# A change to a kernel

A Trainium2 kernel in Tile. Each change is traced through the code before it is run; then its result is given, and at the end why.

## The inputs

From the reference program:

~~~python
D_MODEL = 1024
BATCH = 1
SEQ = 256
DEPTH = 2
GRID_W = 64
CTX_LEN = 256
ROPE_THETA = 10000.0
NORM_EPS = 1e-6
SUBLN_EPS = 1e-5
LN_EPS = 1e-5
Q_BLOCK = 128
A_GROUPS = 8
A_WIDTH = D_MODEL // 2
A_GROUP_DIM = A_WIDTH // A_GROUPS
A_CHUNK = 128
B_HEADS = 4
B_HEAD_DIM = 64
B_V_DIM = 2 * B_HEAD_DIM
B_WIDTH = B_HEADS * B_V_DIM
B_QK = B_HEADS * 2 * B_HEAD_DIM
EVEN_IN = 3 * A_WIDTH + 2 * B_QK + 2 * B_WIDTH
EVEN_MIX = A_WIDTH + B_WIDTH
EVEN_SPLITS = (A_WIDTH, 2 * A_WIDTH, 3 * A_WIDTH, 3 * A_WIDTH + B_QK,
               3 * A_WIDTH + 2 * B_QK, 3 * A_WIDTH + 2 * B_QK + B_WIDTH)
C_HEADS = 8
C_NOPE = 128
C_ROPE = 64
C_V = 128
C_Q_RANK = 256
C_KV_RANK = 128
C_WIDTH = C_HEADS * C_V
ODD_IN = C_Q_RANK + C_KV_RANK + C_ROPE + C_WIDTH
ODD_SPLITS = (C_Q_RANK, C_Q_RANK + C_KV_RANK, C_Q_RANK + C_KV_RANK + C_ROPE)
N_EVEN = (DEPTH + 1) // 2
N_ODD = DEPTH // 2
F32 = jnp.float32
HEAD_DIM = 64
HEADS_A = 8
HEADS_B = 8
HEADS_C = 8
WIDTH = HEADS_A * HEAD_DIM
def setup_inputs(seed=0):
    out = dict(first_inputs(seed))
    for name, value in second_inputs(seed + 1).items():
        if name != "x":
            out[name + "_2"] = value
    return out
def setup_inputs(seed=0):
    import zlib
    import numpy as np
    out = dict(_drawn_inputs(seed))
    spreads = {}
    factors = {'norm_w': 8.0,
     'ada_b': 5.768,
     'a_bs': 8.0,
     'a_ln_w': 8.0,
     'a_ln_b': 8.0,
     'b_lq1': 8.0,
     'b_lk1': 4.053,
     'b_lq2': 189.136,
     'b_lk2': 8.0,
     'b_subln_w': 8.0,
     'c_q_norm_w': 8.0,
     'c_wq_b': 2.697,
     'c_kv_norm_w': 8.0,
     'final_w': 2.702,
     'norm_gain_2': 4.118,
     'forget_bias_2': 2.866}
    for name, (base, spread) in spreads.items():
        noise = np.random.default_rng([zlib.crc32(name.encode()), seed]).standard_normal(out[name].shape)
        drawn = base * np.exp(spread * noise) if base else spread * noise
        out[name] = __import__('jax').numpy.asarray(drawn.astype(out[name].dtype))
    for name, factor in factors.items():
        out[name] = (out[name] * factor).astype(out[name].dtype)
    return out
~~~

## The kernel

This version passes the check below. Parts that the changes do not touch are left out, as marked.

~~~python
import math
from collections import deque
from contextlib import ExitStack
import numpy as np
import concourse.bass as bass
import concourse.tile as tile
from concourse import mybir
from concourse._compat import with_exitstack
import concourse._compat as _compat
def _warn_once_fixed(msg, *args, **kwargs):
    kwargs.pop("level", None)
    pass
_compat.warn_once_per_call_stack = _warn_once_fixed
_compat.log.warn_once_per_call_stack = _warn_once_fixed
try:
    import concourse.bass as _b
    _b.log.warn_once_per_call_stack = _warn_once_fixed
except Exception:
    pass
FT = mybir.dt.float32
FR = mybir.dt.float32r
AF = mybir.ActivationFunctionType
OP = mybir.AluOpType
AX = mybir.AxisListType
D = 1024
S = 256
NT = S // 128
KD = D // 128
BIG = 1e30
LOW = -2e38
GONE = -3e38
TOPK = 64
def _units(w):
    k, n = w.shape
    return w.reshape(k // 256, 2, 128, n // 512, 512).transpose(3, 0, 2, 1, 4).reshape(n // 512, k // 256, 128, 1024)
def _unit1(w):
    k, n = w.shape
    return w.reshape(k // 256, 2, 128, n).transpose(0, 2, 1, 3).reshape(k // 256, 128, 2 * n)
def _fcol(v):
    return v.reshape(-1, 128).T
def _consts():
# ... lines 42 to 58 left out
    def tok(t):
        return t.reshape(NT, 128, -1).transpose(1, 0, 2).reshape(128, -1)
    big = np.concatenate([np.eye(128, dtype=f32), cmask, ctri, up, tok(cosl), tok(sinl), tok(cos2), tok(sin2)], axis=1)
    sel = np.tile(np.eye(2, dtype=f32), (2, 1))
    return big, sel
def _layout(i):
    i = {k: np.asarray(v) for k, v in i.items()}
    o = {}
    o["x"] = i["x"][0].reshape(NT, 128, D)
    o["ctx"] = i["ctx"][0].reshape(NT, 128, D)
    o["cc"] = np.stack([_fcol(i["c"][0]), _fcol(i["c_ctx"])], axis=2)
    o["cols"] = np.concatenate([_fcol(i["norm_w"][0]), _fcol(i["norm_w"][1]), _fcol(i["ada_b"][0]), _fcol(i["ada_b"][1]),
# ... lines 71 to 81 left out
    o["fb"] = i["forget_bias_2"]
    o["ew_out"] = _units(i["even_w_out"][0])
    ow = i["odd_w_in"][0]
    o["ow_in"] = _unit1(ow[:, :448])
    o["ow_z"] = _units(ow[:, 448:])
    wq = i["c_wq_b"][0].reshape(256, 8, 192)
    o["wq"] = _units(np.concatenate([wq[:, :, :128].reshape(256, 1024), wq[:, :, 128:].reshape(256, 512)], axis=1))
# ... lines 89 to 100 left out
def kernel_body(ctx: ExitStack, tc: tile.TileContext, A, out):
    nc = tc.nc
    v_, s_, g_, pe = nc.vector, nc.scalar, nc.gpsimd, nc.tensor
    def pool(name, bufs, space=None):
        kw = {"space": space} if space is not None else {}
        return ctx.enter_context(tc.tile_pool(name=name, bufs=bufs, **kw))
# ... lines 107 to 117 left out
    NHL = 12
    nbuf = {"t1": 6, "t2": 7, "t4": 4, "t8": 8, "a4": 2}
    def T(tag, shape, name="t", dt=FT):
        return (e8 if tag == "t8" else wk).tile(shape, dt, tag=tag, bufs=nbuf[tag], name=name)
    def bc(ap, shape):
        return ap.to_broadcast(shape)
    def tt(eng, o, a, b, op):
        eng.tensor_tensor(o, a, b, op=op)
    def split(src, shape, hi, lo):
        s_.copy(hi, src)
        tt(v_, lo, src, hi.bitcast(FT), OP.subtract)
    def load_unit(ap, n=1024, lo_eng=None, parts=2):
        raw = wp.tile([128, 1024], FT, tag="raw", bufs=4)
        nc.sync.dma_start(raw[:, :n], ap)
        out = []
        m = n // parts
        for c in range(parts):
            hi = wp.tile([128, 512], FR, tag="hi", bufs=NHL, name="hi")
            lo = wp.tile([128, 512], FR, tag="lo", bufs=NHL, name="lo")
            src = raw[:, c * m:(c + 1) * m]
            s_.copy(hi[:, :m], src)
            tt((lo_eng or (v_, v_))[c], lo[:, :m], src, hi[:, :m].bitcast(FT), OP.subtract)
            out.append((hi, lo))
        return out
# ... lines 142 to 144 left out
    AHEAD = 4
    def stage(loads, fn, r=None):
        main.append((loads, fn, r))
    def pump(n=None):
        if n is None:
# ... lines 150 to 162 left out
    def later(fn):
        deferred.append(fn)
    def flush():
        while deferred:
            deferred.pop(0)()
    def drain():
        flush()
        while bg:
            pump(1)
    def run_main(pre=()):
        pre = list(pre)
        for i, (loads, fn, r) in enumerate(main):
            units = pre + [ld() for ld in loads[len(pre):]]
            pre = [ld() for ld in main[i + 1][0][:AHEAD]] if i + 1 < len(main) else []
            if r is not None:
                rate[:2] = r if isinstance(r, tuple) else (r, 1)
            fn(units)
    def loads(ap, n=1024, g=0):
        e = [[(g_ if (2 * u + c) % 4 in ((), (1,), (1, 3), (1, 2, 3), (0, 1, 2, 3))[g] else v_) for c in range(2)]
             for u in range(ap.shape[0])]
        return [(lambda u=u: load_unit(ap[u], n, e[u])) for u in range(ap.shape[0])]
    def mm3(o, lh, ll, rh, rl, first, last):
        pe.matmul(o, lh, rh, start=first, stop=False)
        pe.matmul(o, lh, rl, start=False, stop=False)
        pe.matmul(o, ll, rh, start=False, stop=last)
    def pcopy(o, a, i):
        if i % 2:
            v_.tensor_copy(o, a)
        else:
            s_.copy(o, a)
    def proj_tok(units, n, xts, evac, c0=0, n1=None):
        n1 = n if n1 is None else n1
        for xh, xl, t0, t in xts:
            ps = pm.tile([128, 512], FT, tag="mm")
            o = ps[:, :n1 - c0]
            nk = 2 * len(units)
            for k in range(nk):
                hi, lo = units[k // 2][k % 2]
                mm3(o, xh[:, k, t0:t0 + 128], xl[:, k, t0:t0 + 128], hi[:, c0:n1], lo[:, c0:n1],
                    k == 0, k == nk - 1)
            flush()
            evac(t, o)
            pump()
    def proj_feat(units, xh, xl, evac, c=0):
        nk = 2 * len(units)
        for cb in range(4):
            ps = pm.tile([128, 512], FT, tag="mm")
            o = ps[:, :S]
            for k in range(nk):
                hi, lo = units[k // 2][k % 2]
                b = cb * 128
                mm3(o, hi[:, b:b + 128], lo[:, b:b + 128], xh[:, k, :], xl[:, k, :], k == 0, k == nk - 1)
            flush()
            evac(c * 4 + cb, o)
            pump()
    cs = cst.tile([128, 384 + 128 + 256 + 256 + 64], FT, name="cs")
    ident = cst.tile([128, 128], FT, name="ident")
    sel = cst.tile([4, 2], FT, name="sel")
    cols = cst.tile([128, 16 + 48 + 8], FT, name="cols")
    cc = cst.tile([128, 8, 2], FT, name="cc")
    nrm = cst.tile([128, 384], FT, name="nrm")
    lrow = T("t2", [128, 384], "lrow")
    ln = T("t4", [128, 1024], "ln")
    s_.dma_start(cc, A["cc"])
    s_.dma_start(ident, A["const"][:, 0:128])
    s_.dma_start(sel, A["sel"])
    s_.dma_start(cols, A["cols"])
    start_units = {}
    def ld0(j):
        start_units["a", j] = [load_unit(A["ada0"][j, u], lo_eng=((g_, g_), (v_, v_))[u]) for u in range(2)]
    def ldw(u):
        start_units["w", u] = load_unit(A["ew_in"][1, u])
    h = {nm: T("t8", [128, NT, D], "h_" + nm) for nm in ("x", "ctx")}
    nc.sync.dma_start(h["x"][:, 0, :], A["x"][0])
    ld0(0)
    for nm, t in (("x", 1), ("ctx", 0), ("ctx", 1)):
        nc.sync.dma_start(h[nm][:, t, :], A[nm][t])
    cmask = cs[:, 0:384]
    ctri = cs[:, 384:512]
    up = cs[:, 512:768]
    ones = cst.tile([128, 128], FR, name="ones")
    cosl = cs[:, 768:896].rearrange("p (t d) -> p t d", t=NT)
    sinl = cs[:, 896:1024].rearrange("p (t d) -> p t d", t=NT)
    cos2 = cs[:, 1024:1056].rearrange("p (t d) -> p t d", t=NT)
    sin2 = cs[:, 1056:1088].rearrange("p (t d) -> p t d", t=NT)
    ln_w, ln_b, subln = ln[:, 0:512], ln[:, 512:1024], lrow[:, 0:128]
    qnw, kvnw = nrm[:, 0:256], nrm[:, 256:384]
    mhalf = cst.tile([128, 8], FT, name="mhalf")
    v_.memset(mhalf, -0.5)
    def rsqrt_mean(ssq, n, width, eps):
        ms = sm.tile([128, 8], FT, tag="ms")
        v_.tensor_scalar(ms[:, :n], ssq, 1.0 / width, eps, op0=OP.mult, op1=OP.add)
        r = sm.tile([128, 8], FT, tag="rs")
        tt(g_, r[:, :n], ms[:, :n], mhalf[:, :n], OP.pow)
        return r
    def junk():
        return wk.tile([128, 512], mybir.dt.bfloat16, tag="junk", bufs=1, name="junk")
    def sumsq(src, n):
        ssq = sm.tile([128, 1], FT, tag="ssq")
        s_.activation(junk()[:, :n], src, AF.Square, accum_out=ssq)
        return ssq
    ssqs = {}
    def half_ssq(key, c, src):
        if c == 0:
            ssqs[key] = sm.tile([128, 2], FT, tag="ssqh", bufs=6, name="ssqh")
        s_.activation(junk()[:, :512], src, AF.Square, accum_out=ssqs[key][:, c:c + 1])
    def rsqrt_halves(q, eps):
        ms = sm.tile([128, 1], FT, tag="msh", name="msh")
        v_.tensor_scalar(ms, q[:, 0:1], q[:, 1:2], 1.0 / D, op0=OP.add, op1=OP.mult)
        v_.tensor_scalar(ms, ms, eps, None, op0=OP.add)
        r = sm.tile([128, 1], FT, tag="rsh", name="rsh")
        tt(g_, r, ms, mhalf[:, 0:1], OP.pow)
        return r
    ccs = cst.tile([128, 8, 2], FT, name="ccs")
    s_.activation(ccs, cc, AF.Tanh, scale=0.5)
    v_.scalar_tensor_tensor(ccs, ccs, 1.0, cc, op0=OP.add, op1=OP.mult)
    v_.tensor_scalar(ccs, ccs, 0.5, None, op0=OP.mult)
    c4 = cst.tile([128, 8, 4], FR, name="c4")
    v_.tensor_copy(c4[:, :, 0:2], ccs)
    tt(v_, c4[:, :, 2:4], ccs, c4[:, :, 0:2].bitcast(FT), OP.subtract)
    mod = [cst.tile([128, 8, 2, 2], FT, name=f"mod{l}") for l in range(2)]
    gate = [None, None]
    def mod_write(l, k, p2):
        m = mod[l][:, k]
        for i in range(2):
            b = 16 + 24 * l + 8 * i + k
            v_.tensor_scalar(m[:, i, :], p2[:, i, :], cols[:, b:b + 1], None, op0=OP.add)
        v_.tensor_scalar(m[:, 1, :], m[:, 1, :], 1.0, cols[:, l * 8 + k:l * 8 + k + 1], op0=OP.add, op1=OP.mult)
    def ada_block(j):
        units = start_units.pop(("a", j))
        ps = pT.tile([128, 512], FT, tag="pt", name="ps_ada")
        for k in range(8):
            hi, lo = units[k // 4][k // 2 % 2]
            b = (k % 2) * 256
            pe.matmul(ps[0:4, 0:256], c4[:, k, :], hi[:, b:b + 256], start=k == 0, stop=False)
            pe.matmul(ps[0:4, 0:256], c4[:, k, :], lo[:, b:b + 256], start=False, stop=k == 7)
        row = T("t2", [5, 512], "row")
        s_.copy(row[0:4, 0:256], ps[0:4, 0:256])
        p2 = pO.tile([128, 2, 2], FT, tag="o")
        for i in range(2):
            pe.matmul(p2[:, i, :], row[0:4, i * 128:(i + 1) * 128], sel, start=True, stop=True)
        mod_write(0, j, p2)
    gcol = [cst.tile([128, 8, 2 - l], FT, name=f"gcol{l}") for l in range(2)]
    GG = (0, 0, 0, 0, 0, 0, 0)
    R2 = (0, 0, 1, 0, 1.5, 1.5, 0, 2)
    ADA_P = lambda n: False
    def ada_sums():
        cb = []
        for q in range(2):
            c = T("a4", [128, D], "cb")
            g_.dma_start(c, A["crow"][q].partition_broadcast(128))
            th = T("t4", [128, D], "th")
            s_.activation(th, c, AF.Tanh, scale=0.5)
            v_.scalar_tensor_tensor(c, th, 1.0, c, op0=OP.add, op1=OP.mult)
            s_.mul(c, c, 0.5)
            cb.append(c)
        yield
        for n in range(32):
            l, i, k = (0, 2, n) if n < 8 else (1, n // 8 - 1, n % 8)
            w = wp.tile([128, 1024], FT, tag="raw", bufs=4, name="adaw")
            nc.sync.dma_start(w, A["adaT"][n])
            for q in range(2 - l if i == 2 else 2):
                dst = mod[l][:, k, i, q:q + 1] if i < 2 else gcol[l][:, k, q:q + 1]
                if ADA_P(n):
                    p = T("t4", [128, D], "adap")
                    tt(g_, p, w, cb[q], OP.mult)
                    s_.activation(p, p, AF.Copy, accum_out=dst)
                else:
                    j = wk.tile([128, D], mybir.dt.bfloat16, tag="t2", bufs=nbuf["t2"], name="adaj")
                    v_.tensor_tensor_reduce(j, w, cb[q], 1.0, 0.0, OP.mult, OP.add, dst)
            if k == 7:
                o = mod[l][:, :, i, :] if i < 2 else gcol[l]
                b = 16 + 24 * l + 8 * i
                tt(v_, o, o, bc(cols[:, b:b + 8, None], o.shape), OP.add)
                if i == 1:
                    v_.scalar_tensor_tensor(o, o, 1.0, bc(cols[:, l * 8:l * 8 + 8, None], o.shape), op0=OP.add, op1=OP.mult)
            yield
    def make_gate(l):
        gate[l] = T("t8", [128, 2 - l, D], f"gate{l}")
        for q in range(2 - l):
            for c in range(2):
                dg = T("t2", [128, 4, 128], "dg")
                tt(v_, dg, bc(ident[:, None, :], [128, 4, 128]),
                   bc(gcol[l][:, c * 4:(c + 1) * 4, q:q + 1], [128, 4, 128]), OP.mult)
                dh, dl = (T("t2", [128, 512], "dgs", FR) for _ in range(2))
                df = dg.rearrange("p a b -> p (a b)")
                s_.copy(dh, df)
                tt(v_, dl, df, dh.bitcast(FT), OP.subtract)
                p2 = pS.tile([128, 512], FT, tag="s", name="p2")
                pe.matmul(p2, ones, dh, start=True, stop=False)
                pe.matmul(p2, ones, dl, start=False, stop=True)
                pcopy(gate[l][:, q, c * 512:(c + 1) * 512], p2, c)
                yield
    def norm_rows(src):
        for c in range(2):
            half_ssq("in", c, src[:, c * 512:(c + 1) * 512])
        r = rsqrt_halves(ssqs.pop("in"), 1e-6)
        xs = T("t4", [128, D], "xs")
        v_.tensor_scalar(xs, src, r, None, op0=OP.mult)
        return xs
    def modulate(src, k, l, q, X, sl):
        n = sl.stop - sl.start
        a, b = mod[l][:, k, 1, q:q + 1], mod[l][:, k, 0, q:q + 1]
        f = T("t1", [128, 256], "f")
        v_.tensor_scalar(f[:, :n], src, a, b, op0=OP.mult, op1=OP.add)
        s_.copy(X[0][:, k, sl], f[:, :n])
        tt(v_, X[1][:, k, sl], f[:, :n], X[0][:, k, sl].bitcast(FT), OP.subtract)
    def x_pair(nm, main=True):
        if main:
            return [xp.tile([128, KD, S], FR, tag=f"x{i}", name=f"x{i}_{nm}") for i in range(2)]
        return [T("t8", [128, KD, S], f"x{i}_{nm}", FR) for i in range(2)]
    def transpose_rows(xs, c):
        ps = pT.tile([128, 4, 128], FT, tag="pt")
        for j in range(4):
            pe.transpose(ps[:, j, :], xs[:, c * 512 + j * 128:c * 512 + (j + 1) * 128], ident)
        return ps
    raw_x = T("t8", [128, KD, S], "raw_x")
    raw_c = [T("a4", [128, KD // 2, S], "raw_c") for _ in range(2)]
    raw_t = {"x": lambda j: raw_x[:, j, :], "ctx": lambda j: raw_c[j % 2][:, j // 2, :]}
    ld0(1)
    ldw(0)
    for nm in ("x", "ctx"):
        for t in range(NT):
            xs = norm_rows(h[nm][:, t, :])
            for c in range(2):
                ps = transpose_rows(xs, c)
                sl = slice(t * 128, (t + 1) * 128)
                if nm == "x":
                    pcopy(raw_x[:, c * 4:(c + 1) * 4, sl], ps, c)
                else:
                    for p in range(2):
                        pcopy(raw_c[p][:, c * 2:c * 2 + 2, sl], ps[:, p::2, :], c)
    XL, XC = x_pair("l"), x_pair("c", False)
    xt4 = [(XL[0], XL[1], 0, 0), (XL[0], XL[1], 128, 1), (XC[0], XC[1], 0, 2), (XC[0], XC[1], 128, 3)]
    vn = T("t8", [128, 4, 512], "vn")
    ug = T("t8", [128, 4, 512], "ug")
    def ev_v(t, ps):
        s1 = sm.tile([128, 1], FT, tag="s1")
        s_.activation(vn[:, t, :], ps, AF.Gelu, accum_out=s1)
        mu = sm.tile([128, 1], FT, tag="mu")
        v_.tensor_scalar(mu, s1, 1.0 / 512, None, op0=OP.mult)
        v_.tensor_scalar(vn[:, t, :], vn[:, t, :], mu, None, op0=OP.subtract)
        ssq = sumsq(vn[:, t, :], 512)
        r = rsqrt_mean(ssq, 1, 512, 1e-5)
        v_.scalar_tensor_tensor(vn[:, t, :], vn[:, t, :], r[:, 0:1], ln_w, op0=OP.mult, op1=OP.mult)
        tt(v_, vn[:, t, :], vn[:, t, :], ln_b, OP.add)
    ps4 = [pm.tile([128, 512], FT, tag="mm", name=f"ps{t}") for t in range(3)]
    ps4.append(pS.tile([128, 512], FT, tag="s", name="ps3"))
    SK = 2
    for j in range(KD + SK):
# ... lines 413 to 416 left out
        if j < KD:
            ada_block(j)
            for q, (nm, X) in enumerate((("x", XL), ("ctx", XC))):
                modulate(raw_t[nm](j), j, 0, q, X, slice(0, S))
        if j >= SK:
# ... lines 422 to 430 left out
    def first(units):
        for t in range(4):
            ev_v(t, ps4[t])
        bg2.append(ada_sums())
    stage([], first)
    def ev_u(t, ps):
        s_.activation(ug[:, t, :], ps, AF.Gelu)
    def tok(n, xts, evac, **kw):
        return lambda units: proj_tok(units, n, xts, evac, **kw)
    stage(loads(A["ew_in"][0], g=GG[0]), tok(512, xt4, ev_u), (1, R2[5]))
    lam = cst.tile([128, 4], FT, name="lam")
    sub4 = cst.tile([128, 128], FT, name="sub4")
    lam_init = 0.8 - 0.6 * math.exp(-0.3 * 0)
    def make_lam(units):
        lj = T("t1", [128, 2, 64], "lj")
        for m in range(2):
            b = 128 + 128 * m
            tt(v_, lj[:, m, :], lrow[:, b:b + 64], lrow[:, b + 64:b + 128], OP.mult)
        v_.tensor_reduce(lam[:, 0:2], lj, axis=AX.X, op=OP.add)
        s_.activation(lam[:, 0:2], lam[:, 0:2], AF.Exp)
        tt(v_, lam[:, 2:3], lam[:, 0:1], lam[:, 1:2], OP.subtract)
        v_.tensor_scalar(lam[:, 2:3], lam[:, 2:3], -1.0, -lam_init, op0=OP.mult, op1=OP.add)
        v_.tensor_scalar(sub4, subln, 0.5 * (1.0 - lam_init), None, op0=OP.mult)
    stage([], make_lam)
    def rope64(dst, src, t, nh):
        n = nh * 64
        tmp = T("t2", [128, 512], "ropet")
        tt(v_, dst.rearrange("p (h d) -> p h d", d=64), src.rearrange("p (h d) -> p h d", d=64),
           bc(cosl[:, t, None, :], [128, nh, 64]), OP.mult)
        s5 = src.rearrange("p (h g a j) -> p h g a j", g=2, a=2, j=16)
        t5 = tmp[:, :n].rearrange("p (h g a j) -> p h g a j", g=2, a=2, j=16)
        sn = sinl[:, t, :].rearrange("p (g a j) -> p g a j", g=2, a=2)
        for a in range(2):
            tt(v_, t5[:, :, :, a, :], s5[:, :, :, 1 - a, :], bc(sn[:, None, :, a, :], [128, nh, 2, 16]), OP.mult)
        tt(v_, dst, dst, tmp[:, :n], OP.add)
# ... lines 466 to 476 left out
            def post():
                p4 = transpose_rows(q, 0)
                sl = slice(t * 128, (t + 1) * 128)
                if sc is None:
                    s_.copy(dst[0][:, :, sl], p4)
                    tt(v_, dst[1][:, :, sl], p4, dst[0][:, :, sl].bitcast(FT), OP.subtract)
                else:
                    s_.mul(dst[:, :, sl], p4, sc)
            later(post)
        return f
    def ev_bv(t, ps):
        if t == 0:
            L0["V"] = T("t8", [128, 4, 512], "V")
        pcopy(L0["V"][:, t, :], ps, t)
    def after(fn, *pieces):
        def f(units):
            fn(units)
            for g, c in pieces:
                g(c)
        return f
    def mixing():
        ws = T("t4", [128, 8, 128], "ws")
        nc.sync.dma_start(ws, A["a_ws"])
        for g2 in range(4):
            ps = pO.tile([128, 2, 4, 64], FT, tag="o")
            for j in range(2):
                g = g2 * 2 + j
                pe.matmul(ps[:, j], ws[:, g, :], vn[:, :, g * 64:(g + 1) * 64], start=True, stop=True)
                u = ug[:, :, g * 64:(g + 1) * 64]
                v_.scalar_tensor_tensor(u, ps[:, j], cols[:, 64 + g:65 + g], u, op0=OP.add, op1=OP.mult)
            yield
    stage([], lambda units: bg.append(mixing()))
    stage(loads(A["ew_in"][4], g=GG[4]), tok(512, xt4, ev_qk("KT", None)))
    stage(loads(A["ew_in"][5], g=GG[5]), tok(512, xt4, ev_bv))
    def ev_bz(t, ps):
        if t == 0:
            L0["cat_b"] = T("t8", [128, 4, 512], "cat_b")
        z = L0["cat_b"][:, t, :]
        s_.activation(z, ps, AF.Tanh, scale=0.5)
        v_.scalar_tensor_tensor(z, z, 1.0, ps, op0=OP.add, op1=OP.mult)
    def diff_head(t, hd, o_ps, qs, rr):
        KT, V = L0["KT"], L0["V"]
# ... lines 519 to 521 left out
        rs = sm.tile([128, 2], FT, tag="rsum")
        for m in range(2):
            r = slice(64 * m, 64 * m + 64)
            s = pS.tile([128, 512], FT, tag="s")
            ks = slice(0, 512) if lat else slice(256, 512)
            mm3(s[:, :nk], qs[0][r, hd, :], qs[1][r, hd, :], KT[0][r, hd, ks], KT[1][r, hd, ks], True, True)
            mn = sm.tile([128, 1], FT, tag="mn")
# ... lines 529 to 532 left out
        w = sm.tile([128, 1], FT, tag="wdiff")
# ... lines 534 to 537 left out
        pt = pT.tile([128, 4, 128], FT, tag="pt")
# ... lines 539 to 546 left out
    def skew(gens):
        live = []
        gens = iter(gens)
        while True:
            g = next(gens, None)
            if g is not None:
                live.append(g)
            if not live:
                return
            for g in list(live):
                try:
                    next(g)
                except StopIteration:
                    live.remove(g)
            yield
    def diff_all():
        o_ps, qs, rr = {}, {}, {}
        def one(t, hd):
            if hd == 0:
# ... lines 566 to 569 left out
                o_ps[t] = pO.tile([128, 4, 128], FT, tag="o", name="o_ps")
                rr[t] = sm.tile([128, 4, 2], FT, tag="rr8", bufs=2, name="rr8")
# ... lines 572 to 575 left out
            ssq = sm.tile([128, 4], FT, tag="ssq4")
# ... lines 577 to 579 left out
            tt(v_, r[:, :4], r[:, :4], rr[t][:, :, 0], OP.mult)
            ob = T("t2", [128, 4, 128], "ob")
            for i in range(4):
                v_.scalar_tensor_tensor(ob[:, i, :], o[:, i, :], r[:, i:i + 1], sub4, op0=OP.mult, op1=OP.mult)
            z = L0["cat_b"][:, t, :]
            tt(v_, z, z, ob.rearrange("p h d -> p (h d)"), OP.mult)
        yield from skew(one(t, hd) for t in range(4) for hd in range(4))
    cat = {}
    def concat(c, t):
        nm = "x" if t < NT else "ctx"
        if nm not in cat:
            cat[nm] = x_pair("cat" + nm, t < NT)
        p4 = transpose_rows((ug if c == 0 else L0["cat_b"])[:, t, :], 0)
        sl = slice((t % NT) * 128, (t % NT) * 128 + 128)
        hi, lo = (X[:, c * 4:c * 4 + 4, sl] for X in cat[nm])
        s_.copy(hi, p4)
        tt(v_, lo, p4, hi.bitcast(FT), OP.subtract)
    def ev_az(t, ps):
        z = T("t2", [128, 512], "qtok")
        s_.activation(z, ps, AF.Tanh, scale=0.5)
        v_.scalar_tensor_tensor(z, z, 1.0, ps, op0=OP.add, op1=OP.mult)
        v_.scalar_tensor_tensor(ug[:, t, :], z, 0.5, ug[:, t, :], op0=OP.mult, op1=OP.mult)
        if t in (1, 2):
            for c in range(2):
                later(lambda c=c: concat(c, t - 1))
    def bq(units):
        drain()
        ev = ev_qk("QT", -(64 ** -0.5))
        def f(t, ps):
            ev(t, ps)
            if t == 1:
                bg.append(diff_all())
        proj_tok(units, 512, xt4, f)
    stage(loads(A["ew_in"][3], g=GG[3]), bq, (1, R2[4]))
    stage(loads(A["ew_in"][6], g=GG[6]), tok(512, xt4, ev_bz), (2, R2[0]))
    stage(loads(A["ew_in"][2], g=GG[2]), tok(512, xt4, ev_az), (2, R2[1]))
    def gated_res(l, c, then=None):
        def f(t, ps):
            nm, q = ("x", 0) if t < NT else ("ctx", 1)
            d = h[nm][:, t % NT, c * 512:(c + 1) * 512]
            tmp = T("t2", [128, 512], "res")
            tt(v_, tmp, ps, gate[l][:, q, c * 512:(c + 1) * 512], OP.mult)
            tt(v_, d, d, tmp, OP.add)
            if l == 0 or t < NT:
                half_ssq((nm, t % NT), c, d)
            if l == 1:
                if c == 0 and t == 0:
                    B2["fin"] = row_gain(0)
                    B2["h"] = T("t8", [128, NT, D], "hx")
                hw = B2["h"][:, t, c * 512:(c + 1) * 512]
                tt(v_, hw, d, B2["fin"][:, c * 512:(c + 1) * 512], OP.mult)
                half_ssq(("w", t), c, hw)
            if then is not None:
                then(t)
        return f
    X1, B2 = {}, {}
    def row_gain(i):
        gt = T("t4", [128, D], "gain")
        g_.dma_start(gt, A["rows2"][i].partition_broadcast(128))
        return gt
    def norm1(t):
        nm, q = ("x", 0) if t < NT else ("ctx", 1)
        if t % NT == 0:
            X1[nm] = x_pair("1" + nm, q == 0)
        X = X1[nm]
        r = rsqrt_halves(ssqs.pop((nm, t % NT)), 1e-6)
        xs = T("t4", [128, D], "xs")
        sl = slice((t % NT) * 128, (t % NT + 1) * 128)
        for c in range(2):
            cl = slice(c * 512, (c + 1) * 512)
            v_.tensor_scalar(xs[:, cl], h[nm][:, t % NT, cl], r, None, op0=OP.mult)
        def post():
            for c in range(2):
                ps = transpose_rows(xs, c)
                f = T("t2", [128, 4, 128], "f4")
                for j in range(4):
                    k = c * 4 + j
                    s_.activation(f[:, j, :], ps[:, j, :], AF.Identity, bias=mod[1][:, k, 0, q:q + 1],
                                  scale=mod[1][:, k, 1, q:q + 1])
                hi, lo = X[0][:, c * 4:c * 4 + 4, sl], X[1][:, c * 4:c * 4 + 4, sl]
                v_.tensor_copy(hi, f)
                tt(v_, lo, f, hi.bitcast(FT), OP.subtract)
        later(post)
    def xts2(nm):
        X, t = cat[nm], 0 if nm == "x" else NT
        return [(X[0], X[1], 0, t), (X[0], X[1], 128, t + 1)]
    def reload(nm):
        h[nm] = T("t8", [128, NT, D], "h2_" + nm)
        nc.sync.dma_start(h[nm], A[nm].rearrange("t p d -> p t d"))
    def even_out(units):
        reload("x")
        g = make_gate(0)
        later(lambda: next(g))
        bg.append(g)
        proj_tok(units, 512, xts2("x"), gated_res(0, 0))
        drain()
        reload("ctx")
        for c in range(2):
            for t in (2, 3):
                concat(c, t)
        proj_tok(units, 512, xts2("ctx"), gated_res(0, 0))
    stage(loads(A["ew_out"][0]), even_out, (2, R2[2]))
    stage(loads(A["ew_out"][1]), lambda units: proj_tok(units, 512, xts2("ctx") + xts2("x"), gated_res(0, 1, norm1)),
          (1, R2[3]))
    O1 = {}
    def ev_in(t, ps):
        if t == NT:
            ckq = T("t8", [128, 4, 512], "ckq", FR)
            O1["cq"] = [ckq[:, i, :].rearrange("p (k t) -> p k t", k=2) for i in range(2)]
            O1["ck"] = [ckq[:, 2 + i, :].rearrange("p (k t) -> p k t", k=4) for i in range(2)]
            ckv = T("t8", [128, 4, 512], "ckv", FR)
            O1["kr"] = [ckv[:, i, :].rearrange("p (k t) -> p k t", k=4) for i in range(2)]
            O1["cv"] = [ckv[:, 2 + i, :].rearrange("p (k t) -> p k t", k=4) for i in range(2)]
        cqT, ckT, krT, cv = O1["cq"], O1["ck"], O1["kr"], O1["cv"]
        o = 256 if t < NT else 0
        kt = t + 2 if t < NT else t - 2
        n = T("t2", [128, 448], "cqn")
        ssq = sm.tile([128, 2], FT, tag="ssq2")
        s_.activation(junk()[:, :128], ps[:, o:o + 128], AF.Square, accum_out=ssq[:, 1:2])
        if t < NT:
            s_.activation(junk()[:, :256], ps[:, 0:256], AF.Square, accum_out=ssq[:, 0:1])
            r = rsqrt_mean(ssq[:, 0:1], 1, 256, 1e-6)
            v_.scalar_tensor_tensor(n[:, 0:256], ps[:, 0:256], r[:, 0:1], qnw, op0=OP.mult, op1=OP.mult)
        r = rsqrt_mean(ssq[:, 1:2], 1, 128, 1e-6)
        v_.scalar_tensor_tensor(n[:, 256:384], ps[:, o:o + 128], r[:, 0:1], kvnw, op0=OP.mult, op1=OP.mult)
        s_.copy(cv[0][:, kt, :], n[:, 256:384])
        tt(v_, cv[1][:, kt, :], n[:, 256:384], cv[0][:, kt, :].bitcast(FT), OP.subtract)
        kr = T("t1", [128, 128], "kr")
        if t < NT:
            rope64(kr[:, 0:64], ps[:, 384:448], t, 1)
        else:
            v_.tensor_copy(kr[:, 0:64], ps[:, 128:192])
        v_.tensor_copy(kr[:, 64:128], kr[:, 0:64])
        def post():
            pt = pT.tile([128, 4, 128], FT, tag="pt")
            if t < NT:
                for i in range(2):
                    pe.transpose(pt[:, i, :], n[:, i * 128:(i + 1) * 128], ident)
            pe.transpose(pt[:, 2, :], n[:, 256:384], ident)
            pe.transpose(pt[:, 3, :], kr, ident)
            if t < NT:
                sl = slice(t * 128, (t + 1) * 128)
                s_.copy(cqT[0][:, :, sl], pt[:, 0:2, :])
                tt(v_, cqT[1][:, :, sl], pt[:, 0:2, :], cqT[0][:, :, sl].bitcast(FT), OP.subtract)
            s_.copy(ckT[0][:, kt, :], pt[:, 2, :])
            tt(v_, ckT[1][:, kt, :], pt[:, 2, :], ckT[0][:, kt, :].bitcast(FT), OP.subtract)
            s_.copy(krT[0][:, kt, :], pt[:, 3, :])
            tt(v_, krT[1][:, kt, :], pt[:, 3, :], krT[0][:, kt, :].bitcast(FT), OP.subtract)
        later(post)
    def odd_in(units):
        XL, XC = X1["x"], X1["ctx"]
        proj_tok(units, 448, [(XC[0], XC[1], 0, 2), (XC[0], XC[1], 128, 3)], ev_in, c0=256)
        proj_tok(units, 448, [(XL[0], XL[1], 0, 0), (XL[0], XL[1], 128, 1)], ev_in)
    def ev_silu_t(dst):
        def f(cb, ps):
            s_.activation(dst[:, cb, :], ps, AF.Tanh, scale=0.5)
            v_.scalar_tensor_tensor(dst[:, cb, :], dst[:, cb, :], 1.0, ps, op0=OP.add, op1=OP.mult)
        return f
    def odd_z(c):
        def f(units):
            if c == 0:
                O1["z"] = T("t8", [128, 8, S], "zT")
            proj_feat(units, X1["x"][0], X1["x"][1], ev_silu_t(O1["z"]), c)
        return f
    def ev_qr(t, ps):
        if t == 0:
            O1["qr"] = T("t8", [128, 8, S], "qr", FR)
        q = T("t2", [128, 512], "qtok")
        rope64(q, ps, t, 8)
        q2 = T("t4", [128, 8, 2, 64], "q2", FR)
        q3 = q.rearrange("p (h d) -> p h d", d=64)
        s_.mul(q2[:, :, 0, :], q3, -sc1)
        v_.scalar_tensor_tensor(q2[:, :, 1, :], q3, -sc1, q2[:, :, 0, :].bitcast(FT), op0=OP.mult, op1=OP.subtract)
        def post():
            qs = q2.rearrange("p h a d -> p (h a d)").bitcast(FT)
            for c in range(2):
                pcopy(O1["qr"][:, c * 4:c * 4 + 4, t * 128:(t + 1) * 128], transpose_rows(qs, c), c)
        later(post)
    def odd_qr(units):
        c = O1["cq"]
        proj_tok(units, 512, [(c[0], c[1], 0, 0), (c[0], c[1], 128, 1)], ev_qr)
    def hl(tag, src, name):
        t = T(tag, [128, 2, S], name, FR)
        s_.copy(t[:, 0, :], src)
        tt(v_, t[:, 1, :], src, t[:, 0, :].bitcast(FT), OP.subtract)
        return t
    def odd_qn(c):
        def f(units):
            if c == 0:
                O1["qp"] = [T("t8", [128, 8, S], f"qp{i}", FR) for i in range(2)]
            wk_hi, wk_lo = units[1][0]
            def ev(cb, ps):
                qn = hl("t2", ps, "qn")
                def post():
                    b = slice(cb % 4 * 128, cb % 4 * 128 + 128)
                    p = pm.tile([128, 512], FT, tag="mm", name="qp")
                    mm3(p[:, :S], wk_hi[:, b], wk_lo[:, b], qn[:, 0, :], qn[:, 1, :], True, True)
                    qh, ql = (x[:, cb, :] for x in O1["qp"])
                    s_.mul(qh, p[:, :S], -sc1)
                    v_.scalar_tensor_tensor(ql, p[:, :S], -sc1, qh.bitcast(FT), op0=OP.mult, op1=OP.subtract)
                later(post)
            proj_feat(units[:1], O1["cq"][0], O1["cq"][1], ev, c)
            if c == 1:
                flush()
        return f
    sc1 = (128 + 64) ** -0.5
    def mla_head(hd):
        qp, qr = O1["qp"], O1["qr"]
        kr0, kr1, c0, c1 = (c.rearrange("p k t -> p (k t)") for c in O1["kr"] + O1["ck"])
        cv, zT = O1["cv"], O1["z"]
        es = []
        for t in range(NT):
            sl = slice(t * 128, (t + 1) * 128)
            s = (pS if t == 0 else pm).tile([128, 512], FT, tag="s" if t == 0 else "mm", name="s")
            pe.matmul(s, qr[:, hd, sl], kr0, start=True, stop=False)
            pe.matmul(s, qr[:, hd, sl], kr1, start=False, stop=False)
            mm3(s, qp[0][:, hd, sl], qp[1][:, hd, sl], c0, c1, False, True)
            mx = sm.tile([128, 1], FT, tag="mn")
            v_.tensor_reduce(mx, s, axis=AX.X, op=OP.min)
            e = T("t2", [128, 512], "a")
            rs = sm.tile([128, 2], FT, tag="rsum")
            s_.activation(e, s, AF.Exp, bias=mx, scale=-1.0, accum_out=rs[:, 0:1])
            rr = sm.tile([128, 2], FT, tag="rr")
            v_.reciprocal(rr[:, 0:1], rs[:, 0:1])
            s_.mul(e, e, rr[:, 0:1])
            es.append(e)
        yield
        ph, pl = (T("t4", [128, 4, S], "pt_sb", FR) for _ in range(2))
        for t in range(NT):
            sl = slice(t * 128, (t + 1) * 128)
            pt = transpose_rows(es[t], 0)
            s_.copy(ph[:, :, sl], pt)
            tt(v_, pl[:, :, sl], pt, ph[:, :, sl].bitcast(FT), OP.subtract)
        yield
        o = pO.tile([128, S], FT, tag="o")
        for kt in range(4):
            mm3(o, cv[0][:, kt, :], cv[1][:, kt, :], ph[:, kt, :], pl[:, kt, :], kt == 0, kt == 3)
        oc = hl("t2", o, "oc")
        yield
        if hd == 0:
            O1["o"] = x_pair("o1")
        OT = O1["o"]
        wh, wl = O1["wv"][hd // 4][0]
        b = slice(hd % 4 * 128, (hd % 4 + 1) * 128)
        ov = pm.tile([128, 512], FT, tag="mm", name="ov")[:, :S]
        mm3(ov, wh[:, b], wl[:, b], oc[:, 0, :], oc[:, 1, :], True, True)
        f = T("t1", [128, 256], "f")
        v_.scalar_tensor_tensor(f, ov, 0.5, zT[:, hd, :], op0=OP.mult, op1=OP.mult)
        s_.copy(OT[0][:, hd, :], f)
        tt(v_, OT[1][:, hd, :], f, OT[0][:, hd, :].bitcast(FT), OP.subtract)
    def mla_go(units):
        O1["wv"] = units
        bg.append(skew(mla_head(hd) for hd in range(8)))
    stage(loads(A["ow_in"], 896), odd_in, (0, R2[6]))
    stage(loads(A["ow_z"][0]), odd_z(0), (0, R2[7]))
    stage(loads(A["wq"][2]), odd_qr)
    for c in range(2):
        stage([lambda c=c: load_unit(A["wq"][c, 0]), lambda c=c: load_unit(A["wk"][c], 512, parts=1)], odd_qn(c))
    stage([lambda c=c: load_unit(A["wv"][c], 512, parts=1) for c in range(2)], mla_go)
    stage(loads(A["ow_z"][1]), after(odd_z(1), (lambda l: [*make_gate(l)], 1)), 1)
    stage([], lambda units: drain())
    def norm2(l, t, r=None):
        if t == 0:
            B2["X"] = x_pair("b2")
        X = B2["X"]
        if r is None:
            r = rsqrt_halves(ssqs.pop(("h", t)), 1e-6)
        xs = T("t4", [128, D], "xs")
        sl = slice(t * 128, (t + 1) * 128)
        for c in range(2):
            cl = slice(c * 512, (c + 1) * 512)
            v_.scalar_tensor_tensor(xs[:, cl], B2["h"][:, t, cl], r, B2["gain"][:, cl], op0=OP.mult, op1=OP.mult)
        def post():
            for c in range(2):
                ps = transpose_rows(xs, c)
                hi, lo = X[0][:, c * 4:c * 4 + 4, sl], X[1][:, c * 4:c * 4 + 4, sl]
                s_.copy(hi, ps)
                tt(v_, lo, ps, hi.bitcast(FT), OP.subtract)
        later(post)
    def between(t):
        if t == 0:
            B2["gain"] = row_gain(1)
        r = rsqrt_halves(ssqs.pop(("x", t)), 1e-6)
        q = ssqs.pop(("w", t))
        m = sm.tile([128, 2], FT, tag="mb", name="mb")
        v_.tensor_scalar(m[:, 0:1], q[:, 0:1], q[:, 1:2], 1.0 / D, op0=OP.add, op1=OP.mult)
        v_.tensor_scalar(m[:, 1:2], r, r, m[:, 0:1], op0=OP.mult, op1=OP.mult)
        v_.tensor_scalar(m[:, 1:2], m[:, 1:2], 1e-6, None, op0=OP.add)
        r2 = sm.tile([128, 2], FT, tag="r2b", name="r2b")
        tt(g_, r2[:, 0:1], m[:, 1:2], mhalf[:, 0:1], OP.pow)
        tt(v_, r2[:, 1:2], r2[:, 0:1], r, OP.mult)
        norm2(0, t, r2[:, 1:2])
        s_.mul(B2["h"][:, t, :], B2["h"][:, t, :], r)
    def odd_out(c, then=None):
        def f(units):
            OT = O1["o"]
            proj_tok(units, 512, [(OT[0], OT[1], 0, 0), (OT[0], OT[1], 128, 1)], gated_res(1, c, then))
        return f
    stage(loads(A["ow_out"][0]), odd_out(0))
    stage(loads(A["ow_out"][1]), odd_out(1, between))
    def rope16(dst, src, t, nh):
        s3 = src.rearrange("p (h d) -> p h d", d=64)
        d3 = dst.rearrange("p (h d) -> p h d", d=64)
        ab = T("t1", [128, 2, 8, 16], "rab")
        a, b = ab[:, 0], ab[:, 1]
        tt(v_, a[:, :nh], s3[:, :, 0:16], bc(cos2[:, t, None, :], [128, nh, 16]), OP.mult)
        for i in range(2):
            tt(v_, b[:, :nh, 8 * i:8 * i + 8], s3[:, :, 8 - 8 * i:16 - 8 * i],
               bc(sin2[:, t, None, 8 * i:8 * i + 8], [128, nh, 8]), OP.mult)
        tt(v_, d3[:, :, 0:16], a[:, :nh], b[:, :nh], OP.add)
    kbd = []
    RATE = (3, 1, 1)
    def layer2(l):
        Y = {}
        def xts():
            X = B2["X"]
            return [(X[0], X[1], 0, 0), (X[0], X[1], 128, 1)]
        def w2(c, fn, r=None):
            stage(loads(A["w2"][l, c]), fn, r)
        def toks(n, evac):
            return lambda units: proj_tok(units, n, xts(), evac)
        def feats(evac, c=0):
            return lambda units: proj_feat(units, B2["X"][0], B2["X"][1], evac, c)
        def ev_rope(get):
            def f(t, ps):
                dst = get(t)[:, t, :]
                s_.copy(dst, ps)
                rope16(dst, ps, t, 8)
            return f
        def q_split(src, sc):
            q = T("t2", [128, 2, S], "qs", FR)
            s_.mul(q[:, 0, :], src, sc)
            v_.scalar_tensor_tensor(q[:, 1, :], src, sc, q[:, 0, :].bitcast(FT), op0=OP.mult, op1=OP.subtract)
            return q
        def k_split(src, i):
            kb = kbd[i]
            for hh in range(2):
                r = slice(64 * hh, 64 * hh + 64)
                k2 = src[r].rearrange("p (k c) -> p k c", k=2)
                s_.copy(kb[r, 0, :, hh, :], k2)
                tt(v_, kb[r, 1, :, hh, :], k2, kb[r, 0, :, hh, :].bitcast(FT), OP.subtract)
            return kb
        def pair_scores(q, kb):
            s0 = pS.tile([128, 512], FT, tag="s", name="s0")
            k0, k1 = (kb[:, i].rearrange("p k h c -> p (k h c)") for i in range(2))
            mm3(s0[:, 0:256], q[:, 0, 0:128], q[:, 1, 0:128], k0[:, 0:256], k1[:, 0:256], True, True)
            s1 = pS.tile([128, 512], FT, tag="s", name="s1")
            mm3(s1, q[:, 0, 128:256], q[:, 1, 128:256], k0, k1, True, True)
            s1 = s1.rearrange("p (k h c) -> p k h c", k=2, h=2)
            return lambda hh: (s0[:, hh * 128:hh * 128 + 128], s1[:, :, hh, :])
        def hviews(x):
            return x[:, 0:128], x[:, 128:384].rearrange("p (k c) -> p k c", k=2)
        def get_qi(t):
            if t == 0:
                Y["qi"] = T("t4", [128, NT, 512], "qi")
            return Y["qi"]
        w2(12, toks(512, ev_rope(get_qi)), 0)
        def ev_misc(t, ps):
            if t == 0:
                dsa = T("a4", [128, 1024], "dsa")
                Y["isc"], Y["dbias"], Y["kiT"] = dsa[:, 0:384], dsa[:, 384:768], dsa[:, 768:1024]
                Y["wi"] = sm.tile([128, NT, 8], FT, tag="wi", bufs=1, name="wi")
                Y["fl"] = sm.tile([128, NT, 8], FT, tag="fl", bufs=1, name="fl")
                Y["fb"] = sm.tile([128, 8], FT, tag="fb", bufs=1, name="fb")
# ... lines 944 to 950 left out
            pt = pT.tile([128, 4, 128], FT, tag="pt")
            pe.transpose(pt[:, 0, :], k, ident)
            v_.tensor_copy(Y["kiT"][:, t * 128:(t + 1) * 128], pt[:, 0, :])
        def misc(units):
            xh, xl = B2["X"]
            ps = pm.tile([128, 512], FT, tag="mm")
# ... lines 957 to 962 left out
            pt = pT.tile([128, 4, 128], FT, tag="pt")
# ... lines 964 to 968 left out
            bg.append(fox_sum())
        stage(loads(A["w2m"][l], 160), misc, 0)
        def fox_sum():
            fl = Y["fl"]
            def t16(tag):
                return sm.tile([128, NT, 8], FT, tag=tag, bufs=1, name=tag)
# ... lines 975 to 990 left out
            cps = pO.tile([8, S], FT, tag="o")
# ... lines 992 to 995 left out
            Y["cd"] = dr.tile([8, S], FT, tag="cd", name="cd")
            g_.dma_start(Y["cd"], cT)
            yield
        def fox_bias(hd):
            b = T("t1", [128, 384], "fbias")
            cd = Y["cd"]
            g_.dma_start(b[:, 0:128], cd[hd, 0:128].partition_broadcast(128))
            g_.dma_start(b[:, 128:384], cd[hd].partition_broadcast(128))
            for c in (0, 256):
                tt(g_, b[:, c:c + 128], b[:, c:c + 128], cmask[:, 0:128], OP.add)
            return b
        def select():
# ... lines 1008 to 1010 left out
            def one(pr):
                pt = pT.tile([128, 4, 128], FT, tag="pt")
# ... lines 1013 to 1031 left out
            for _ in range(TOPK // 8):
                for t, sl in halves:
                    m8 = sm.tile([128, 8], FT, tag="m8")
# ... lines 1035 to 1040 left out
        def attention(n):
            QK, V, gT, O = Y["QK", n], Y["V", n], Y["gT", n], Y["O", n]
            def one(pr):
                bias = [cmask if n == 0 else Y["dbias"] if n == 1 else fox_bias(pr * 2 + hh) for hh in range(2)]
                if n < 2:
                    pt = pT.tile([128, 4, 128], FT, tag="pt")
# ... lines 1047 to 1055 left out
                for hh in range(2):
                    e = T("t2", [128, 512], "a")[:, 0:384]
                    mn = sm.tile([128, 2], FT, tag="mn2")
                    rs = sm.tile([128, 2], FT, tag="rsum")
# ... lines 1060 to 1064 left out
                    rr = sm.tile([128, 2], FT, tag="rr")
# ... lines 1066 to 1071 left out
                for hh in range(2):
                    pt = pT.tile([128, 4, 128], FT, tag="pt")
# ... lines 1074 to 1079 left out
                o = pO.tile([128, S], FT, tag="o", name="o")
# ... lines 1081 to 1090 left out
        for n in range(3):
            def get(i, n=n):
                def f(t):
                    if t == 0 and i == 0:
                        Y["QK", n] = T("t8", [128, 2, NT, 512], "QK")
                    return Y["QK", n][:, i]
                return f
            def ev_c(i, n=n):
                def f(cb, ps):
                    if cb == 0 and i == 0:
                        Y["QK", n] = T("t8", [128, 2, 4, S], "QK")
                    pcopy(Y["QK", n][:, i, cb, :], ps, cb + i)
                return f
            def ev_v2(t, ps, n=n):
                if t == 0:
                    VG = T("t8", [128, 8, S], "VG")
                    Y["V", n] = VG[:, 0:4, :].rearrange("p a b -> p (a b)").rearrange("p (t n) -> p t n", t=NT)
                    Y["gT", n] = VG[:, 4:8, :]
                pcopy(Y["V", n][:, t, :], ps, t)
            def ev_g2(cb, ps, n=n):
                ev_silu_t(Y["gT", n])(cb, ps)
            def start_attn(units, n=n):
                O2 = T("t8", [128, 8, S], "O2", FR)
                Y["O", n] = [O2[:, 0:4, :], O2[:, 4:8, :]]
                bg.append(attention(n))
# ... lines 1116 to 1118 left out
            w2(4 * n + 3, feats(ev_g2))
            stage([], start_attn)
        for n in range(3):
            for c in range(2):
                def merge(units, n=n, c=c):
                    if c == 0:
                        Y["tm", n] = T("t8", [128, 8, S], "tm")
                    tm = Y["tm", n]
                    proj_feat(units, B2["X"][0], B2["X"][1],
                              lambda cb, ps: s_.activation(tm[:, cb, :], ps, AF.Tanh, scale=0.5), c)
                w2(13 + 2 * n + c, merge, 1)
            def ev_y(cb, ps, n=n):
# ... lines 1131 to 1142 left out
                if n == 2:
                    M = Y["M"]
                    s_.copy(M[0][:, cb, :], mg[:, cb, :])
                    tt(v_, M[1][:, cb, :], mg[:, cb, :], M[0][:, cb, :].bitcast(FT), OP.subtract)
            for c in range(2):
                def branch(units, n=n, c=c):
                    if n == 2:
                        drain()
                    O = Y["O", n]
                    proj_feat(units, O[0], O[1], lambda cb, ps: ev_y(cb, ps, n), c)
                stage(loads(A["wb"][l, n, c]), branch)
        def res(c):
            def f(t, ps):
                d = B2["h"][:, t, c * 512:(c + 1) * 512]
                if c == 0 and t == 0:
                    B2["gain" if l == 0 else "fin"] = row_gain(2 if l == 0 else 3)
                v_.scalar_tensor_tensor(d, ps, 0.25, d, op0=OP.mult, op1=OP.add)
                half_ssq(("h", t), c, d)
                if c == 1 and l == 0:
                    norm2(1, t)
                if c == 1 and l == 1:
                    last(t)
            return f
        for c in range(2):
            def fin(units, c=c):
                M = Y["M"]
                proj_tok(units, 512, [(M[0], M[1], 0, 0), (M[0], M[1], 128, 1)], res(c))
            stage(loads(A["wo2"][l, c]), fin)
    def last(t):
        r = rsqrt_halves(ssqs.pop(("h", t)), 1e-6)
        y = T("t4", [128, D], "y")
        for c in range(2):
            cl = slice(c * 512, (c + 1) * 512)
            v_.scalar_tensor_tensor(y[:, cl], B2["h"][:, t, cl], r, B2["fin"][:, cl], op0=OP.mult, op1=OP.mult)
            nc.sync.dma_start(out[t * 128:(t + 1) * 128, cl], y[:, cl])
    def mk_kbd(units):
        for i in range(2):
            kb = T("a4", [128, 2, 2, 2, 128], "kbd", FR) if i == 0 else cst.tile([128, 2, 2, 2, 128], FR, name="kbd1")
            z = T("t2", [128, 512], "zero")
            g_.memset(z, 0.0)
            for c in range(2):
                v_.tensor_copy(kb[:, c].rearrange("p k h c -> p (k h c)"), z)
            kbd.append(kb)
# ... lines 1186 to 1189 left out
def kernel(**inputs):
# ... lines 1191 to 1196 left out
    for name, a in _layout(inputs).items():
        arrays[f"in_{name}_dram"] = a
        aps[name] = nc.dram_tensor(f"in_{name}_dram", a.shape, _mybir.dt.from_np(a.dtype), kind="ExternalInput").ap()
    out = nc.dram_tensor("out_0_dram", (S, D), _mybir.dt.from_np(np.dtype("float32")), kind="ExternalOutput").ap()
# ... lines 1201 to 1205 left out
~~~

## The check

Each version is built for the chip and then run in the instruction-level simulator with its race detector on. The run must end, and the outputs must be finite and agree with the reference within bounds. A version can fail by a data race, a semaphore race, a deadlock, NaN or inf, wrong values, a read of memory that it has not written, or a refusal by the build. The simulator fills memory that was never written with NaN and refuses most reads of bytes that still belong to an earlier tile. Tile gives a tile its slot at its first write; tiles of one tag take their slots in the order in which the code first writes them, while other ready work may be reordered; a deadlock over slots is found when the kernel is built.

## Change 1, to the kernel above

~~~diff
--- before.py
+++ after.py
@@ -303,8 +303,9 @@
             pe.matmul(p2[:, i, :], row[0:4, i * 128:(i + 1) * 128], sel, start=True, stop=True)
         mod_write(0, j, p2)
     gcol = [cst.tile([128, 8, 2 - l], FT, name=f"gcol{l}") for l in range(2)]
+    G2 = (2, 2, 2)
     GG = (0, 0, 0, 0, 0, 0, 0)
-    R2 = (0, 0, 1, 0, 1.5, 1.5, 0, 2)
+    R2 = (0, 0, 1, 1, 1.5, 1.5, 1, 1)
     ADA_P = lambda n: False
     def ada_sums():
         cb = []
@@ -679,7 +680,7 @@
                 concat(c, t)
         proj_tok(units, 512, xts2("ctx"), gated_res(0, 0))
     stage(loads(A["ew_out"][0]), even_out, (2, R2[2]))
-    stage(loads(A["ew_out"][1]), lambda units: proj_tok(units, 512, xts2("ctx") + xts2("x"), gated_res(0, 1, norm1)),
+    stage(loads(A["ew_out"][1], g=G2[0]), lambda units: proj_tok(units, 512, xts2("ctx") + xts2("x"), gated_res(0, 1, norm1)),
           (1, R2[3]))
     O1 = {}
     def ev_in(t, ps):
@@ -830,8 +831,8 @@
     def mla_go(units):
         O1["wv"] = units
         bg.append(skew(mla_head(hd) for hd in range(8)))
-    stage(loads(A["ow_in"], 896), odd_in, (0, R2[6]))
-    stage(loads(A["ow_z"][0]), odd_z(0), (0, R2[7]))
+    stage(loads(A["ow_in"], 896, g=G2[1]), odd_in, (0, R2[6]))
+    stage(loads(A["ow_z"][0], g=G2[2]), odd_z(0), (0, R2[7]))
     stage(loads(A["wq"][2]), odd_qr)
     for c in range(2):
         stage([lambda c=c: load_unit(A["wq"][c, 0]), lambda c=c: load_unit(A["wk"][c], 512, parts=1)], odd_qn(c))
~~~

### Trace

1. The diff, hunk by hunk.
   - Constants: `G2 = (2, 2, 2)` is new. `R2[3]` goes 0→1, `R2[6]` 0→1 and `R2[7]` 2→1. `R2[2]`, `R2[4]` and `R2[5]` keep their values.
   - `ew_out[1]`: its loads get `g=2`, touching tags `raw`, `hi` and `lo`. Its second rate becomes 1.
   - `ow_in` and `ow_z[0]`: loads get `g=2`; second rates become 1 and 1. No shape, bank or index changes directly.

2. What does `g=2` select? `(2 * u + c) % 4 in (1, 3)` gives `g_`. For u=0, the values are 0 and 1: c=0 goes to `v_`, c=1 to `g_`. For u=1 they are 2 and 3, and for u=3 again 2 and 3: the same split. `ew_out[1]`, `ow_in` and `ow_z[0]` each have 1024/256 = 4 units, so `e` has four rows and `e[u]` exists. `G2` is defined above every stage that uses it.

3. Is the moved instruction legal on its engine? It is `tt((lo_eng or (v_, v_))[c], lo[:, :m], src, hi[:, :m].bitcast(FT), OP.subtract)`. `raw`, `hi` and `lo` all come from `wp`, the same pool in which `ld0` already runs this exact call with `(g_, g_)` and the same dtypes. No operand is PSUM, which the Trainium skill's PSUM page forbids to GpSimd; the matmuls read `lo` later from SBUF. For `ow_in`, n=896 gives m=448, within the 512 columns; `proj_tok` reads at most `n1=448`. Every byte read is written.

4. Can the move leave `lo` unordered? The writer reads `hi` (ScalarE) and `raw` (DMA), and PE reads `lo`. All are tile accesses, whose waits are generated for whichever engine is named. The GPSIMD page's warning concerns a Pool instruction reading partitions another core wrote in the previous one; here each core reads and writes its own partitions, and both inputs come from other engines through tracked accesses.

5. Which pieces does the second rate drive? `pump` is left out, but `bg2.append(ada_sums())` is the only printed use of `bg2`. Taking one step per unit of rate, the counts are: `ew_in[0]`, `[4]`, `[5]`, `[3]` at 1.5 over 4 pumps each = 24; `[6]` and `[2]` = 0; `even_out` = 4, so 28. The first step makes `cb`; step n+2 handles n. Thus n=0..26 is done by the end of `even_out`.

6. Is `mod[1]` ready for `norm1`? It needs n=8..23, ending at step 25. The rates up to that stage are unchanged, and the old `ew_out[1]` rate was 0, so the new version can only be further ahead. `gcol[0]` (n=0..7) is likewise unaffected.

7. Is `gcol[1]` (n=24..31) ready for `make_gate(1)`? Formerly `ow_z[0]` gave 4×2 = 8 steps after `even_out`. Now `ew_out[1]` gives 4 (n=27..30), `odd_in` finishes n=31 on its first pump, including the `bc(cols...)` addition, and `ow_z[0]` could give 4 more. That is 12 against 8. The reader comes after `odd_z(1)` in `ow_z[1]`, well later.

8. Can the new interleaving block slots? During `ew_out[1]`, `run_main` has already emitted four `ow_in` loads. `hi` holds 12: `ew_out[1]` uses 8, leaving 4 for `ow_in` u=0,1 once `ew_out[0]` finishes. Units 2 and 3 wait, holding two of four `raw` slots. `adaw` n=27 takes a slot freed by u=0 or 1, and its reduce needs only `cb` and one `t2` slot. So n=27..29 cycle through the two free slots without waiting for `ew_out[1]`'s last matmul.

9. Could `t2` (7 slots) close a cycle? In `ew_out[1]`, order is `res`, `adaj`, then `f4` at the next flush. Each is short-lived, and an `adaj` depends on `raw` slots freed after `ew_out[0]`, not on a later `res`. In `odd_in`, `cqn` lives to the next flush, with `ropet` and one `adaj`: below seven. `cb[0]` keeps its `a4` slot until n=31, now earlier; `dsa` and `kbd` come later.

10. Can GpSimd itself stall in a cycle? A `lo` write waiting for a slot sits beside the `pow` of `rsqrt_halves`, which feeds `norm1` and then `ow_in`. Tile's scheduler allocates before it orders, so ready `pow` work passes a slotless `lo`. The `lo` slots are freed by `ew_out[1]`'s matmuls, which depend on `cat`, not on `norm1`'s `pow`. No cycle follows.

11. Weighing: no value changes, since both engines do the same subtraction and the ada steps only move earlier. The riskiest new access is `gcol[1]` read by `make_gate(1)`, closed by 12 steps against the former 8. The remaining doubt is the unseen `pump` and slot pressure on `raw`. The forecast is that the version passes.

Verdict before the run: it passes the check (chance of passing: 91 in 100).

### Result

The version passed the check.

## Why change 1 passed

A near version read memory that it had not written, or went out of bounds:

~~~text
RuntimeError: Attempt to read data for sbuf tensor gcol1_138 (id: 33) accessed memory that's partially uninitialized
~~~

From that version to this one:

~~~diff
--- before.py
+++ after.py
@@ -304,6 +304,7 @@
         mod_write(0, j, p2)
     gcol = [cst.tile([128, 8, 2 - l], FT, name=f"gcol{l}") for l in range(2)]
+    G2 = (2, 2, 2)
     GG = (0, 0, 0, 0, 0, 0, 0)
-    R2 = (0, 0, 1, 0, 1.5, 1.5, 0, 0)
+    R2 = (0, 0, 1, 1, 1.5, 1.5, 1, 1)
     ADA_P = lambda n: False
     def ada_sums():
@@ -680,5 +681,5 @@
         proj_tok(units, 512, xts2("ctx"), gated_res(0, 0))
     stage(loads(A["ew_out"][0]), even_out, (2, R2[2]))
-    stage(loads(A["ew_out"][1]), lambda units: proj_tok(units, 512, xts2("ctx") + xts2("x"), gated_res(0, 1, norm1)),
+    stage(loads(A["ew_out"][1], g=G2[0]), lambda units: proj_tok(units, 512, xts2("ctx") + xts2("x"), gated_res(0, 1, norm1)),
           (1, R2[3]))
     O1 = {}
@@ -831,6 +832,6 @@
         O1["wv"] = units
         bg.append(skew(mla_head(hd) for hd in range(8)))
-    stage(loads(A["ow_in"], 896), odd_in, (0, R2[6]))
-    stage(loads(A["ow_z"][0]), odd_z(0), (0, R2[7]))
+    stage(loads(A["ow_in"], 896, g=G2[1]), odd_in, (0, R2[6]))
+    stage(loads(A["ow_z"][0], g=G2[2]), odd_z(0), (0, R2[7]))
     stage(loads(A["wq"][2]), odd_qr)
     for c in range(2):
~~~

The riskiest read is `make_gate(1)`, which runs after `odd_z(1)` and reads all eight columns of `gcol[1]`. The background generator `ada_sums()` writes them, and the second rates decide how far it has gone.

It needs 33 steps: one for `cb`, then step n+2 for `n`. If `pump` (left out) takes one step per unit of rate, four stages at 1.5 over 4 pumps give 24 steps and `even_out` gives 4, 28 in all. So `n` has reached 26.

In the near version, `R2[3]`, `R2[6]` and `R2[7]` are 0. The rate of `1` on `ow_z[1]` then adds 4 steps, to 32, which ends at `n` = 30. Column 7 of `gcol[1]` stays unwritten, as does the bias addition done at `k == 7`. That matches "gcol1_138 ... partially uninitialized".

`R2 = (0, 0, 1, 1, 1.5, 1.5, 1, 1)` gives 4 steps in `ew_out[1]`, and the 33rd falls on the first pump of `odd_in`, well before the read. The kernel before change 1 relied on `R2[7]` = 2 instead.

The deciding rule comes from the code and the message: every byte of a tile that a VectorE instruction such as the one in `make_gate(1)` reads must be written before code order reaches that reader. `G2` only moves legal SBUF subtractions to GpSimd.

On a chip. No chip run of this version is shown, and a pass in the simulator leaves that open.

The trace in hindsight. The forecast was right. Steps 5 and 7 decided it: 28 steps by the end of `even_out`, 5 still needed, 12 supplied by the end of `ow_z[0]` against 8 in the kernel before the change (the stages between it and `ow_z[1]` carry no rate of their own and keep the last one, which adds more). The near version's failure, one step short, fits that count.

Steps 5 to 7 rest on the left-out `pump`, and the count of one step per unit of rate was an assumption. Step 10's "allocates before it orders" was a guess about the builder. Step 9's "`dsa` and `kbd` come later" partly rests on left-out lines, since the stage that calls `mk_kbd` is not printed. The pass settles slot pressure on `raw`, `hi`, `lo` and `t2` for this build only.

To carry over. When a change retunes the rates that drive a background generator, count its steps up to each stage and check that the last one, here the 33rd, comes before the first reader of what it writes.
